# A change to a kernel

A Trainium2 kernel in raw Bass. Each change is traced through the code before it is run; then its result is given, and at the end why.

## The inputs

From the reference program:

~~~python
D_MODEL = 2048
BATCH = 1
SEQ = 256
DEPTH = 1
CHUNK = 64
Q_BLOCK = 128
MIX_WIDTH = D_MODEL
MLA_HEADS = 8
MLA_Q_RANK = 512
MLA_KV_RANK = 256
MLA_NOPE_DIM = 128
MLA_ROPE_DIM = 64
MLA_V_DIM = 128
FOX_HEADS = 8
FOX_HEAD_DIM = 128
D_FF = 5632
MACARON_WEIGHT = 0.5
ROPE_THETA = 10000.0
EPS = 1e-6
N_MOD = 9
FOX_WIDTH = FOX_HEADS * FOX_HEAD_DIM
IN_SIZES = (MLA_Q_RANK, MLA_KV_RANK, MLA_ROPE_DIM, FOX_WIDTH, FOX_WIDTH, FOX_WIDTH, FOX_HEADS)
IN_WIDTH = sum(IN_SIZES)
IN_OFFSETS = tuple(int(v) for v in np.cumsum(IN_SIZES)[:-1])
kernel_name = "hybrid_mla_fox_macaron_adaln_block"
_drawn_inputs = setup_inputs
def setup_inputs(seed: int = 0) -> dict:
    key = jax.random.key(seed)
    ks = jax.random.split(key, 32)
    f32 = jnp.float32
    L, D = DEPTH, D_MODEL
    def w(k, shape, fan_in, mult=1.0):
        return jax.random.normal(k, shape, f32) * (mult * fan_in ** -0.5)
    def gain(k, dim):
        return 1.0 + 0.05 * jax.random.normal(k, (L, dim), f32)
    return {
        "x": jax.random.normal(ks[0], (BATCH, SEQ, D), f32),
        "c": jax.random.normal(ks[1], (BATCH, D), f32),
        "w_ada": w(ks[2], (L, D, N_MOD * D), D, 0.5),
        "b_ada": 0.02 * jax.random.normal(ks[3], (L, N_MOD * D), f32),
        "g_ffn1_pre": gain(ks[4], D),
        "g_ffn1_post": gain(ks[5], D),
        "w1_gate": w(ks[6], (L, D, D_FF), D),
        "w1_up": w(ks[7], (L, D, D_FF), D),
        "w1_down": w(ks[8], (L, D_FF, D), D_FF),
        "g_mix_pre": gain(ks[9], D),
        "g_mix_post": gain(ks[10], D),
        "w_in": w(ks[11], (L, D, IN_WIDTH), D),
        "b_forget": jax.random.uniform(ks[12], (L, FOX_HEADS), f32, 1.0, 4.0),
        "g_q_a": gain(ks[13], MLA_Q_RANK),
        "w_uq": w(ks[14], (L, MLA_Q_RANK, MLA_HEADS * (MLA_NOPE_DIM + MLA_ROPE_DIM)), MLA_Q_RANK),
        "g_kv_a": gain(ks[15], MLA_KV_RANK),
        "w_ukv": w(ks[16], (L, MLA_KV_RANK, MLA_HEADS * (MLA_NOPE_DIM + MLA_V_DIM)), MLA_KV_RANK),
        "w_o": w(ks[17], (L, MIX_WIDTH, D), MIX_WIDTH),
        "g_ffn2_pre": gain(ks[18], D),
        "g_ffn2_post": gain(ks[19], D),
        "w2_gate": w(ks[20], (L, D, D_FF), D),
        "w2_up": w(ks[21], (L, D, D_FF), D),
        "w2_down": w(ks[22], (L, D_FF, D), D_FF),
    }
def setup_inputs(seed=0):
    import zlib
    import numpy as np
    out = dict(_drawn_inputs(seed))
    spreads = {}
    factors = {'g_ffn1_pre': 5.306,
     'g_ffn1_post': 6.992,
     'g_mix_pre': 3.447,
     'g_mix_post': 3.882,
     'g_q_a': 8.0,
     'g_kv_a': 6.447,
     'g_ffn2_pre': 5.647,
     'g_ffn2_post': 8.0}
    for name, (base, spread) in spreads.items():
        noise = np.random.default_rng([zlib.crc32(name.encode()), seed]).standard_normal(out[name].shape)
        drawn = base * np.exp(spread * noise) if base else spread * noise
        out[name] = __import__('jax').numpy.asarray(drawn.astype(out[name].dtype))
    for name, factor in factors.items():
        out[name] = (out[name] * factor).astype(out[name].dtype)
    return out
~~~

## The kernel

This version passes the check below. Parts that the changes do not touch are left out, as marked.

~~~python
from contextlib import ExitStack
import numpy as np
import concourse.bass as bass
from concourse import mybir
F32 = mybir.dt.float32
F32R = mybir.dt.float32r
BF16 = mybir.dt.bfloat16
ALU = mybir.AluOpType
ACT = mybir.ActivationFunctionType
AX_X = mybir.AxisListType.X
P = 128
SEQ = 256
TT = SEQ // P
D = 2048
KD = D // P
FF = 5632
Q_RANK, KV_RANK = 512, 256
NOPE, ROPE, DV = 128, 64, 128
# ... lines 19 to 21 left out
N_MOD = 9
IN_WIDTH = Q_RANK + KV_RANK + ROPE + 3 * HEADS * P + HEADS
NB = 512
FB = FF // NB
DB = D // NB
# ... lines 27 to 30 left out
C_ID, C_TRI, C_ONE = 0, P, 2 * P
C_COS, C_SIN = 3 * P, 3 * P + TT * ROPE // 2
C_ALL = 3 * P + TT * ROPE
G_PRE = {"ffn1": 144, "mix": 176, "ffn2": 208}
# ... lines 35 to 42 left out
OPEN = 8
OPEN_FF = OPEN // 2
WOVEN = "WW" + 44 * "AW" + 2 * "AAW"
def pattern(n_w, ada_after):
    seq = []
    for u in range(n_w):
        seq.append(("W", u))
        for _ in range(ada_after.count(u)):
            seq.append(("A", sum(k == "A" for k, _ in seq)))
    return seq
def woven(text):
    return [(kind, text[:n].count(kind)) for n, kind in enumerate(text)]
class Block:
    def __init__(self, at, seq, products, slot0=None):
        self.r, self.w, self.a, self.g, self.m = at["r"], at["w"], at["a"], at["g"], at["m"]
        self.seq = seq
        self.nw = sum(k == "W" for k, _ in seq)
        self.na = len(seq) - self.nw
        at["r"] += len(seq)
        at["w"] += self.nw
        self.w_end = at["w"]
        at["a"] += self.na
        at["g"] += products
        self.slot0 = slot0
        assert slot0 is not None or self.na % 8 == 0
        self.sums = [q for q in range(N_MOD * DB) if self.a <= 8 * q + 7 < at["a"]]
        self.slots = [self.slot_of(8 * q - self.a) for q in self.sums]
        at["m"] += bool(self.sums)
    def r_of(self, u):
        return self.r + self.seq.index(("W", u))
    def r_sums(self):
        return self.r + self.seq.index(("A", 8 * self.sums[-1] + 7 - self.a)) + 1
    def quarter(self, u):
        return (self.a + u) // 8, (self.a + u) % 8
    def slot_of(self, u):
        return u // 8 if self.slot0 is None else (self.quarter(u)[0] - self.slot0) % 2
def make_plan():
    at = dict(r=0, w=0, a=0, g=0, m=0)
    pl = {}
    pl["pre"] = [Block(at, woven(WOVEN.count("W") * "W"), 3 * OPEN)]
    at["a"] += 2 * KD * DB // 2
    gu_ada = pattern(16, [4, 5, 7, 8, 10, 11, 13, 14])
    gu = pattern(16, [])
# ... lines 86 to 96 stand in the diff
    pl["uq"] = [Block(at, pattern(2, []), 1) for _ in range(3)]
    pl["ukv"] = [Block(at, pattern(1, []), 1) for _ in range(4)]
    wo_q = at["a"] // 8
    pl["wo"] = [Block(at, pattern(8, after), 1, wo_q)
                for after in ([5, 6, 7, 7], [1, 3, 4, 5, 6, 7], [1, 3, 4, 5, 6, 7], [])]
# ... lines 102 to 104 left out
    order = [kind for blocks in sorted(pl.values(), key=lambda v: v[0].r) for b in blocks for kind, _ in b.seq]
    assert len(order) == at["r"]
    tp, owner = {}, []
    def fills(name, n, by):
# ... lines 109 to 120 stand in the diff
            fills("qr", 2, "v")
            fills("pt", 2 * HEADS, "a")
            fills("gatemix", 4, "a")
    taken = [(o, owner[:n + 1].count(o)) for n, o in enumerate(owner)]
    return pl, tp, taken, order
def build(nc, A, const, out):
    pl, tp, taken, order = make_plan()
    ctx = ExitStack()
    with ctx:
        def sb(name, shape, dt=F32):
            return ctx.enter_context(nc.sbuf_tensor(name, shape, dt))
        def sem(name):
            return ctx.enter_context(nc.semaphore(name))
        mod = sb("mod", [P, N_MOD * KD])
        a_col = sb("a_col", [P, KD])
# ... lines 136 to 139 left out
        with nc.sbuf_tensor("raw", [P, RING, 2, NB], F32) as raw:
# ... lines 141 to 147 left out
        tmp = sb("tmp", [P, 2, NB])
        h_hi = sb("h_hi", [P, KD, SEQ], F32R)
        h_lo = sb("h_lo", [P, KD, SEQ], F32R)
        with ExitStack() as mix:
            def mx(name, shape, dt=F32):
                return mix.enter_context(nc.sbuf_tensor(name, shape, dt))
# ... lines 154 to 169 left out
        with ExitStack() as start:
            start_acc = start.enter_context(nc.sbuf_tensor("start_acc", [P, 2, 2, NB], F32))
            start.enter_context(nc.sbuf_tensor("start_gap", [P, 8 * chunk], F32))
            part = [start.enter_context(nc.sbuf_tensor("part0", [P, OPEN_FF, TT, NB], F32))]
            start_raw = start.enter_context(nc.sbuf_tensor("start_raw", [P, START_RING, 2, NB], F32))
            part.append(start.enter_context(nc.sbuf_tensor("part1", [P, OPEN_FF, TT, NB], F32)))
# ... lines 176 to 184 left out
        rstd = sb("rstd", [P, TT])
# ... lines 186 to 190 left out
        ident = cst[:, C_ID:C_ID + P]
        tri = cst[:, C_TRI:C_TRI + P]
        ones = cst[:, C_ONE:C_ONE + P]
        gate_mix = v_mla[:, :, :].rearrange("p t n -> p (t n)")
        q_rope = y[:, :, D - HEADS * ROPE:D]
        gate_ffn = y[:, 1, :]
# ... lines 197 to 200 left out
        pair = [ctx.enter_context(nc.psum_tensor(f"pair{i}", [P, TT, NB], F32)) for i in range(2)]
        tps = ctx.enter_context(nc.psum_tensor("tps", [P, 2, NB], F32))
        mps = ctx.enter_context(nc.psum_tensor("mps", [P, 2, NB], F32))
# ... lines 204 to 212 left out
        w_used = sem("w_used")
        evac = [sem(f"evac{i}") for i in range(2)]
        t_full = sem("t_full")
        t_taken = {"v": sem("t_taken_v"), "a": sem("t_taken_a")}
        t_hi = sem("t_hi")
        h_ready = sem("h_ready")
        sum_ready = sem("sum_ready")
        mod_ready = sem("mod_ready")
        gate_ready = sem("gate_ready")
        half_used = sem("half_used")
        sq_ready = sem("sq_ready")
# ... lines 224 to 228 left out
        xn_ready = sem("xn_ready")
        xn_ready_a = sem("xn_ready_a")
        cols_full = sem("cols_full")
        setup = sem("setup")
# ... lines 233 to 238 stand in the diff
        start_sum = sem("start_sum")
        forget_landed = sem("forget_landed")
        rot_ready = sem("rot_ready")
        fz_v = sem("fz_v")
# ... lines 243 to 260 left out
        N_X0, N_Y1, N_X1, N_QA, N_KV, N_YM, N_XM, N_Y2 = 0, 1, 3, 4, 5, 6, 8, 9
        SQ = {N_Y1: 0, N_QA: 8, N_KV: 10, N_YM: 12, N_Y2: 20}
        XSQ = {N_X0: 0, N_X1: 4, N_XM: 8}
        XN = {"ffn1": 0, "mix": DB, "ffn2": 2 * DB}
        HR = {"ffn1": 0, "mix": 8, "qa": 16, "kv": 18, "ffn2": 19}
        TH = {}
        n_th = 0
        for k, n in (("mod1", 8), ("hid1", 2 * FB), ("modmix", 8), ("qa", 2), ("kv", 1), ("mod2", 8), ("hid2", 2 * FB)):
            TH[k] = n_th
            n_th += n
# ... lines 271 to 281 stand in the diff
            return part[v % OPEN // OPEN_FF][:, v % OPEN_FF]
        block = ctx.enter_context(nc.Block())
        @block.sync
        def _(sp):
            ada = A["w_ada"].rearrange("(p j) n -> p j n", j=KD)
            def load(r, src, n=NB, i=0, per=0, per_w=0, more=None):
                if r >= RING:
                    before = r - RING
                    assert not per or order[before:r] == order[before + per:r + per]
                    if order[before] == "W":
                        sp.wait_ge(w_used, plus(order[:before + 1].count("W"), i, per_w))
                    else:
                        sp.wait_ge(raw_used, plus(before + 1, i, per))
                sp.dma_start(raw[:, r % RING, :, 0:n], src).then_inc(raw_landed[r % RING], 16)
                if more is not None:
                    sp.dma_start(raw[:, r % RING, :, n:n + more.shape[2]], more).then_inc(raw_landed[r % RING], 16)
            def stream(b, unit, i=0, per=0, per_w=0, per_q=0):
                for n, (kind, u) in enumerate(b.seq):
                    if kind == "W":
                        src, cols, more = unit(u)
# ... lines 302 to 309 left out
            def gate_up(gate, up, cb):
                g, v = unit_of(gate, NB, cb * NB), unit_of(up, NB, cb * NB)
                return lambda u: g(u) if u < 8 else v(u - 8)
            both = A["w_ada"].rearrange("(p j) (v n) -> p j v n", j=KD, n=D)
            def start_unit(w):
                turn, at, half = w // (2 * OPEN), w // 2 % OPEN, w % 2
# ... lines 316 to 340 left out
            for f, gu, down in (("1", "gu1", "down1"), ("2", "gu2", "down2")):
# ... lines 342 to 359 left out
                for b in range(8):
                    if b == 1:
# ... lines 362 to 365 left out
                        for part in range(4):
                            src = rows[0:32] if part < 3 else rows[96:128]
# ... lines 368 to 374 left out
                def load_heads(b, part):
                    for u in range(b.nw):
                        src, heads, width = part(u)
# ... lines 378 to 402 left out
        def _(act):
            def hi_unit(b, u, i=0, per=0, per_w=0, n=NB):
                r, w = b.r_of(u), b.w + u
                act.wait_ge(raw_landed[r % RING], landed(r, i, per))
                if per or w >= HI_RING:
                    act.wait_ge(w_used, plus(w - HI_RING + 1, i, per_w))
                nc.scalar.activation(w_hi[:, w % HI_RING, :, 0:n], raw[:, r % RING, :, 0:n], ACT.Copy).then_inc(hi_ready, 1)
            def square_x(k, n):
# ... lines 411 to 415 left out
                act.drain()
# ... lines 417 to 420 left out
            def normalise(k, tiles=(1,)):
                act.wait_ge(ref_ready, k + 1)
                for h in range(DB):
                    c = slice(h * NB, (h + 1) * NB)
                    for t in tiles:
                        nc.scalar.activation(y[:, t, c], x[:, t, c], ACT.Copy,
                                             scale=rstd[:, t:t + 1]).then_inc(xn_ready_a if t else xn_ready, 1)
            def root(k, t=slice(0, TT)):
                act.wait_ge(ms_ready, k + 1)
                nc.scalar.activation(rstd[:, t], inv_ms[:, t], ACT.Sqrt).then_inc(rstd_ready, 1)
            def hi_piece(cp, dst):
                nc.scalar.activation(dst[:, 2 * cp:2 * cp + 2, :],
                                     tmp[:, cp % 2, :].rearrange("p (c t) -> p c t", c=2),
                                     ACT.Copy).then_inc(t_hi, 1)
            def hi_mod(name, cp, dst):
                act.wait_ge(t_taken["v"], taken[tp[name] + cp][1])
# ... lines 437 to 461 stand in the diff
                if t_prev is not None:
                    act.wait_ge(t_full, plus(t_prev, i, per_t))
                for t in range(TT):
                    ins = nc.scalar.activation(s[:, t, :], pair[b.g % 2][:, t, :], ACT.Silu)
                ins.then_inc(evac[b.g % 2], 1)
            def hi_hid(t0, c0, i=0, per_t=0):
                for k in range(2):
                    act.wait_ge(t_full, plus(t0 + k + 1, i, per_t))
# ... lines 470 to 472 left out
            def gate_row(dst, t0, j0, n):
                for j in range(n):
                    act.wait_ge(t_full, t0 + j + 1)
                    nc.scalar.activation(dst[:, (j0 + j) * NB:(j0 + j + 1) * NB], tps[:, (t0 + j) % 2, :],
                                         ACT.Copy).then_inc(t_taken["a"], 1)
            def square_y(b, k, blk):
                act.wait_ge(w_used, b.w_end)
                act.drain()
# ... lines 481 to 483 left out
            def branch_end(b, k_y, half, k_x=None, following=None):
                warm_root()
                for t in range(TT):
                    if t == 0:
                        act.wait_ge(half_used, half)
                    else:
                        act.wait_ge(w_used, b.w_end)
                    act.drain()
                    nc.scalar.activation(s[:, t, :], pair[b.g % 2][:, t, :], ACT.Square,
                                         accum_out=ssq[:, t, DB - 1:DB]).then_inc(sq_ready, 1)
                    root(k_y + t, slice(t, t + 1))
                    if k_x is not None and t == 0:
                        hi_unit(following, 0)
                        hi_unit(following, 1)
                        square_x(k_x, 0)
# ... lines 499 to 505 stand in the diff
            act.dma_start(c_col[:, 0, :], A["c"].rearrange("o (p j) -> (o p) j", j=KD)).then_inc(c_landed, 16)
            act.dma_start(cst[:], const["cst"]).then_inc(small_landed, 16)
            act.dma_start(y[:, 0, 2 * P:4 * P], const["masks"]).then_inc(small_landed, 16)
            act.dma_start(y[:, 0, 0:P], A["b_ada"].rearrange("(r c) -> r c", c=P)[0:P, :]).then_inc(small_landed, 16)
            act.dma_start(y[0:N_MOD * KD - P, 0, P:2 * P],
                          A["b_ada"].rearrange("(r c) -> r c", c=P)[P:, :]).then_inc(small_landed, 16)
            act.dma_start(y[N_MOD * KD - P:G_QA - P, 0, P:2 * P], const["gains"]).then_inc(small_landed, 16)
# ... lines 513 to 521 left out
            def start_hi(w):
                b, u = start_weight(w)
                hi_unit(b, u)
            def put_back(v):
                act.drain()
                for t in range(TT):
# ... lines 528 to 536 stand in the diff
                turn, at = v // OPEN, v % OPEN
                if v < 4 * OPEN - 2:
                    start_hi(2 * v + 4)
                    start_hi(2 * v + 5)
                if turn < 3:
                    act.wait_ge(w_used, 2 * v + 2)
                    for t in range(TT):
                        ins = nc.scalar.activation(partial(v)[:, t, :], pair[v % 2][:, t, :], ACT.Copy)
                    ins.then_inc(evac[v % 2], 1)
                elif at % 2 == 0:
                    t0 = tp["hid1"] + at
                    if at:
                        hi_hid(t0 - 2, (at // 2 - 1) * 4)
                    silu(pl["gu1"][at // 2], t_prev=t0 if at else None, w=2)
                elif v < 4 * OPEN - 2:
                    act.wait_ge(evac[v % 2], v // 2 + 1)
                if OPEN <= v + 2 < 4 * OPEN:
# ... lines 554 to 560 stand in the diff
                    normalise(N_XM)
                    modulate("mod2", HR["ffn2"], 6, first)
                    for u in range(8, 16):
                        if u == 12:
                            silu(first)
                        hi_unit(first, u)
                for start, count in RUNS[gu]:
                    b, t0 = pl[gu][start], tp["hid" + f] + 2 * (start - 1)
# ... lines 569 to 580 left out
                k_y = N_Y1 if f == "1" else N_Y2
# ... lines 582 to 591 left out
                win = pl["win"]
# ... lines 593 to 635 left out
                uq, ukv, wo = pl["uq"], pl["ukv"], pl["wo"]
# ... lines 637 to 654 left out
                for n in range(1, N_ATT + 6):
# ... lines 656 to 661 left out
                    if m < N_ATT:
# ... lines 663 to 668 left out
                        for t in range(TT):
                            k0, k1 = (0, P) if t == 0 else (P, 3 * P)
                            ins = nc.scalar.activation(prob[:, m % 4, k0:k1], bank[:, k0:k1], ACT.Exp,
                                                       bias=nbias[:, m % 2, t:t + 1], scale=-1.0,
# ... lines 673 to 694 left out
        def _(dve):
            def lo_unit(b, u, i=0, per=0, per_w=0, n=NB):
                r, w = b.r_of(u), b.w + u
                dve.wait_ge(hi_ready, plus(w + 1, i, per_w))
                nc.vector.tensor_tensor(w_lo[:, r % RING, :, 0:n], raw[:, r % RING, :, 0:n],
                                        w_hi[:, w % HI_RING, :, 0:n], ALU.subtract).then_inc(raw_used, 1)
# ... lines 701 to 727 left out
            def run(b, tasks=None, i=0, per=0, per_w=0, start=0, stop=None, n=NB, before=None):
                a = b.seq.index(("W", start)) if start else 0
                z = b.seq.index(("W", stop)) if stop else len(b.seq)
                for at in range(a, z):
                    kind, u = b.seq[at]
                    if kind == "A":
                        ada_unit(b, at, u, i, per)
                        continue
                    if before is not None:
                        before(u)
                    if tasks and u in tasks:
                        tasks[u]()
                    lo_unit(b, u, i, per, per_w, n)
            def mod_columns(b, i=0, per_q=0):
                k, c0 = DB * len(b.sums), plus(DB * b.sums[0], i, DB * per_q)
                dve.wait_ge(sum_ready, plus(b.m + 1, i, int(per_q > 0)))
                for j in range(len(b.sums)):
                    nc.vector.tensor_reduce(ada_sum[:, j * DB:(j + 1) * DB],
                                            mps[:, j, :].rearrange("p (c k) -> p c k", c=DB), AX_X, ALU.add)
                dve.drain()
                nc.vector.tensor_tensor(mod[:, bass.ds(c0, k)], ada_sum[:, 0:k], col[:, bass.ds(c0, k)],
                                        ALU.add).then_inc(mod_ready, 1)
            def power(k, width, columns, t=slice(0, TT)):
# ... lines 751 to 755 left out
                if columns > 1:
                    nc.vector.tensor_reduce(ms[:, t], ssq[:, t, 0:columns], AX_X, ALU.add)
                    dve.drain()
# ... lines 759 to 761 left out
                dve.drain()
                nc.vector.reciprocal(inv_ms[:, t], ms[:, t]).then_inc(ms_ready, 1)
            def refine(k, t=slice(0, TT)):
                dve.wait_ge(rstd_ready, k + 1)
                r, v, m = rstd[:, t], newton[:, t], ms[:, t]
                nc.vector.scalar_tensor_tensor(v, r, -0.5, r, ALU.mult, ALU.mult)
                dve.drain()
                nc.vector.tensor_tensor(v, v, m, ALU.mult)
# ... lines 770 to 780 stand in the diff
                                        tmp[:, cp % 2, :].rearrange("p (c t) -> p c t", c=2),
                                        dst_hi[:, 2 * cp:2 * cp + 2, :], ALU.subtract).then_inc(h_ready, 1)
            def scale_piece(t0, cp, gain, shift):
                dve.drain()
                dve.wait_ge(t_full, t0 + cp + 1)
                for c in range(2):
                    k, half = 2 * cp + c, slice(c * SEQ, (c + 1) * SEQ)
                    out, bank = tmp[:, cp % 2, half], tps[:, (t0 + cp) % 2, half]
                    if shift is None:
                        ins = nc.vector.tensor_scalar(out, bank, gain[:, k:k + 1], None, ALU.mult)
                    else:
                        ins = nc.vector.tensor_scalar(out, bank, gain[:, k:k + 1], shift[:, k:k + 1],
                                                      ALU.mult, ALU.add)
# ... lines 794 to 821 stand in the diff
                dve.drain()
                return mod[:, v * KD:(v + 1) * KD]
            def gate_columns(v, post, weight):
                nc.vector.scalar_tensor_tensor(g_col[:], mod[:, v * KD:(v + 1) * KD], weight,
                                               col[:, post:post + KD], ALU.mult, ALU.mult).then_inc(gate_ready, 1)
            def hidden(b, i=0, per_w=0, per_g=0):
                g = b.g + 1
                dve.wait_ge(evac[b.g % 2], plus(b.g // 2 + 1, i, per_g))
                dve.wait_ge(w_used, plus(b.w_end, i, per_w))
                for t in range(TT):
                    ins = nc.vector.tensor_tensor(s[:, t, :], s[:, t, :], pair[g % 2][:, t, :], ALU.mult)
                ins.then_inc(evac[g % 2], 1)
            def lo_hid(t0, th0, c0, i=0, per_t=0):
                for k in range(2):
                    dve.wait_ge(t_hi, plus(th0 + k + 1, i, per_t))
                    nc.vector.tensor_tensor(hid_lo[:, bass.ds(c0 + 2 * k, 2), :],
                                            tps[:, (t0 + k) % 2, :].rearrange("p (c t) -> p c t", c=2),
                                            hid_hi[:, bass.ds(c0 + 2 * k, 2), :],
                                            ALU.subtract).then_inc(t_taken["v"], 1)
            def evac_y(b, k, blk, gate, gate_fill, tiles=range(TT)):
                dve.wait_ge(t_taken["a"], taken[gate_fill][1])
                c = slice(blk * NB, (blk + 1) * NB)
                for t in tiles:
                    dve.wait_ge(sq_ready, SQ[k] + 2 * blk + t + 1)
# ... lines 846 to 863 stand in the diff
                dve.wait_ge(small_landed, SMALL)
                nc.vector.tensor_copy(msk[:, 0, :], ident)
                nc.vector.tensor_scalar(msk[:, 1:3, :], y[:, 0, 2 * P:4 * P].rearrange("p (m q) -> p m q", m=2),
                                        -1.0, None, ALU.mult)
                dve.wait_ge(cols_full, 1)
                nc.vector.tensor_copy(col[:], mps[:, 1, 0:V_ROWS]).then_inc(setup, 1)
# ... lines 870 to 910 left out
                if n:
                    lo_hid(tp["hid1"] + 2 * (n - 1), TH["hid1"] + 2 * (n - 1), 4 * (n - 1))
            for f, gu, down in (("1", "gu1", "down1"), ("2", "gu2", "down2")):
                first, th = pl[gu][0], TH["hid" + f]
# ... lines 915 to 923 stand in the diff
                    with dve.Fori(0, count) as i:
                        def last_block():
                            hidden(before, i, 16, 1)
                            if before.sums and (b.sums or count == 1):
# ... lines 928 to 931 left out
                b0, last = pl[down][0], pl[gu][-1]
                dve.drain()
# ... lines 934 to 940 left out
                k_y = N_Y1 if f == "1" else N_Y2
                fills = [tp["gate" + f] + j for j in range(DB)]
                for n, b in enumerate(pl[down]):
                    def last_down(n=n):
                        if n:
                            evac_y(pl[down][n - 1], k_y, n - 1, gate_ffn, fills[n - 1])
                            if pl[down][n - 1].sums:
# ... lines 948 to 961 stand in the diff
                    refine(N_QA)
                    for t in range(TT):
                        ins = nc.vector.tensor_scalar(y[:, t, 0:Q_RANK], pair[b.g % 2][:, t, :], rstd[:, t:t + 1],
                                                      None, ALU.mult)
                    ins.then_inc(evac[b.g % 2], 1)
                def take_kv():
# ... lines 968 to 977 left out
                    ins.then_inc(evac[b.g % 2], 1)
                    dve.drain()
# ... lines 980 to 991 left out
                half = ROPE // 2
                cos = cst[:, C_COS:C_COS + TT * half].rearrange("p (t e) -> p t e", t=TT)
                sin = cst[:, C_SIN:C_SIN + TT * half].rearrange("p (t e) -> p t e", t=TT)
                def copy_fill(n, dst, rows=P, width=2):
                    dve.wait_ge(t_full, n + 1)
                    src = tps[0:rows, n % 2, 0:width * SEQ]
                    if width > 1:
                        src = src.rearrange("p (c t) -> p c t", c=width)
# ... lines 1000 to 1063 left out
                uq, ukv, wo = pl["uq"], pl["ukv"], pl["wo"]
# ... lines 1065 to 1114 left out
                lo_unit(wo[0], 4)
                for n, b in enumerate(wo):
                    tasks = {}
                    if n:
                        if wo[n - 1].sums:
# ... lines 1120 to 1126 stand in the diff
                w, r = b.w + u, b.r_of(u)
                for kk in range(2):
                    o = pair[g % 2][:, t, 0:n]
                    hi = lhs_hi[:, k0 + kk, t * P:(t + 1) * P]
                    lo = lhs_lo[:, k0 + kk, t * P:(t + 1) * P]
# ... lines 1132 to 1136 left out
            def unit(b, u, lhs_hi, lhs_lo, k0, g, first, last, i=0, per=0, per_w=0, n=NB, added=False):
# ... lines 1138 to 1140 left out
                ins.then_inc(w_used, 1)
            def turned_unit(b, u, rhs_hi, rhs_lo, k0, g, first, last):
                w, r = b.w + u, b.r_of(u)
                pe.wait_ge(raw_used, r + 1)
                for kk in range(2):
                    hi, lo = rhs_hi[:, k0 + kk, :], rhs_lo[:, k0 + kk, :]
# ... lines 1147 to 1155 left out
            def skewed_units(b, lhs_hi, lhs_lo, chunk_of, i=0, per=0):
                for t in range(TT):
                    for u in range(b.nw - 4, b.nw):
# ... lines 1159 to 1161 left out
                        if t:
                            ins.then_inc(w_used, 1)
                    if t == 0:
                        ins.then_inc(half_used, 1)
            def bank_free(g, i=0, per_g=0):
                if per_g or g >= 2:
                    pe.wait_ge(evac[g % 2], plus(g // 2, i, per_g))
            def fill_free(n):
                if n >= 2:
                    who, count = taken[n - 2]
                    pe.wait_ge(t_taken[who], count)
            def transposes(n, parts, free=True):
                if free:
                    fill_free(n)
                for k, src in enumerate(parts):
                    rows = src.shape[1]
                    ins = nc.tensor.transpose(tps[0:rows, n % 2, k * P:(k + 1) * P], src, ident)
                ins.then_inc(t_full, 1)
            def turn_x(n, k, cp):
                if cp % 2 == 0:
# ... lines 1182 to 1191 stand in the diff
            def start_tile(tile, j, first, last):
                column = ones[:, 0:1] if j is None else c_col[:, 1, j:j + 1]
                for k in range(2 * DB):
                    c = slice((k % 4) * P, (k % 4 + 1) * P)
# ... lines 1196 to 1199 left out
            def start_columns(e):
                pe.wait_ge(start_used, by_dve(KD * (e + 1)))
                if e:
                    pe.wait_ge(gain_ready, e)
# ... lines 1204 to 1210 left out
            def sum_columns(b, i=0, per=0, per_m=0):
                pe.wait_ge(raw_used, plus(b.r_sums(), i, per))
                if per_m or b.m:
                    pe.wait_ge(mod_ready, plus(b.m, i, per_m))
                for k in range(DB * len(b.sums)):
                    c = slice((k % 4) * P, (k % 4 + 1) * P)
                    ins = nc.tensor.transpose(mps[:, k // 4, c], acc[:, b.slots[k // 4], c], ident)
                ins.then_inc(sum_ready, 1)
# ... lines 1219 to 1222 left out
            def gate_up(b, i=0, per=0, per_w=0, per_g=0, ready=None, after=None, ahead=None):
                for u in range(16):
                    if ahead is not None:
                        ahead(u)
                    g = b.g + u // 8
                    if u % 8 == 0:
                        bank_free(g, i, per_g)
                    if ready is not None and u < 8:
                        pe.wait_ge(h_ready, ready + u + 1)
                    unit(b, u, h_hi, h_lo, 2 * (u % 8), g, u % 8 == 0, u % 8 == 7, i, per, per_w)
                    if after is not None and u == 2:
                        after()
# ... lines 1235 to 1250 left out
            for v in range(4 * OPEN):
# ... lines 1252 to 1256 left out
                for half in range(2):
                    b, u = start_weight(2 * v + half)
                    if at == 0:
                        pe.wait_ge(h_ready, HR["ffn1"] + 2 * turn + half + 1)
# ... lines 1261 to 1266 left out
                if turn == 3 and at % 2 == 0 and at:
                    pe.wait_ge(evac[1], v // 2)
                    turn_s(tp["hid1"] + at - 2)
            sum_columns(pl["gu1"][OPEN_FF - 1])
            for f, gu, down in (("1", "gu1", "down1"), ("2", "gu2", "down2")):
# ... lines 1272 to 1278 stand in the diff
                    before, b, at = pl[gu][start - 1], pl[gu][start], 2 * (start - 1)
                    with pe.Fori(0, count) as i:
                        def turn_last():
                            pe.wait_ge(evac[(before.g + 1) % 2], (before.g + 1) // 2 + 1 + i)
                            pe.wait_ge(t_taken["v"], by_v + at + i * 2)
# ... lines 1284 to 1287 left out
                last = pl[gu][-1]
                gate_rows("ffn" + f, tp["gate" + f])
                pe.wait_ge(evac[(last.g + 1) % 2], (last.g + 1) // 2 + 1)
                turn_s(tp["hidlast" + f])
                who, count = taken[tp["hidlast" + f] + 1]
                for n, b in enumerate(pl[down]):
                    bank_free(b.g)
                    for u in range(18 if n == DB - 1 else 22):
# ... lines 1296 to 1305 stand in the diff
                for n, b in enumerate(win):
# ... lines 1307 to 1313 stand in the diff
                        else:
                            unit(b, u, h_hi, h_lo, 2 * u, b.g, u == 0, u == 7,
                                 n=KV_RANK + ROPE + HEADS if n == 1 else NB)
                        if n and u == (7 if n <= 3 else 5):
                            prev = win[n - 1]
                            if n <= 2:
                                pe.wait_ge(evac[prev.g % 2], prev.g // 2 + 1)
# ... lines 1321 to 1338 left out
                uq, ukv, wo = pl["uq"], pl["ukv"], pl["wo"]
# ... lines 1340 to 1393 left out
                wo = pl["wo"]
# ... lines 1395 to 1398 left out
                for n in range(N_ATT + 5):
                    if n < N_ATT:
                        if n == 2:
                            pe.wait_ge(evac[ukv[3].g % 2], ukv[3].g // 2 + 1)
                        if n == HEADS:
                            who, count = taken[tp["qr"] + 1]
# ... lines 1405 to 1440 left out
    half = ROPE // 2
    inv = np.float32(10000.0) ** (-np.arange(half, dtype=np.float32) / np.float32(half))
    ang = np.arange(SEQ, dtype=np.float32)[:, None] * inv[None, :].astype(np.float32)
    for at, f in ((C_COS, np.cos), (C_SIN, np.sin)):
# ... lines 1445 to 1476 left out
~~~

## The check

Each version is built for the chip and then run in the instruction-level simulator with its race detector on. The run must end, and the outputs must be finite and agree with the reference within bounds. A version can fail by a data race, a semaphore race, a deadlock, NaN or inf, wrong values, a read of memory that it has not written, or a refusal by the build. The simulator fills memory that was never written with NaN and refuses most reads of bytes that still belong to an earlier tile. The race detector takes semaphore waits and drains, with what follows from them, as order. Queue order serves between TensorE's matmuls and transposes, except in the row-tile case below; on another engine it does not order a compute instruction's write after an earlier compute instruction's read, whatever the distance. It also counts as data races, when nothing orders them, two engines on one PSUM bank and 32-partition quadrant, reads included; two matmuls from different row tiles of one tiling mode into one bank and quadrant; and two Pool instructions in which different Q7 cores both read or both write the same 16 partitions, the cores being counted from each operand's start partition. A wait on an engine's compute instruction covers its earlier compute instructions. Most reads of SBUF or PSUM bytes last written under another tensor's name are refused, padding included.

## Change 1, to the kernel above

~~~diff
--- before.py
+++ after.py
@@ -86,11 +86,11 @@
     gu_ada0 = pattern(16, list(range(8, 16)))
     open_q = at["a"] // 8
     pl["gu1"] = [Block(at, woven(text), 2, open_q) for text in ("WWAWAW", "WWAWAW", "WWAWWA", "WWAWAW")]
-    pl["gu1"] += [Block(at, gu_ada, 2) for b in range(OPEN_FF, FB - 2)]
+    pl["gu1"] += [Block(at, gu_ada, 2) for b in range(OPEN_FF, FB - 4)]
     more_q = at["a"] // 8 - 1
-    gu_more = [1, 3, 4, 5, 7, 8, 9, 11, 12, 13, 14, 15]
-    pl["gu1"] += [Block(at, pattern(16, gu_more), 2, more_q) for b in range(2)]
-    pl["down1"] = [Block(at, pattern(22, list(range(4, 20))), 1) for n in range(DB)]
+    gu_more = [4, 5, 6, 7, 8, 9, 10, 11, 12, 13, 14, 15]
+    pl["gu1"] += [Block(at, pattern(16, gu_more), 2, more_q) for b in range(4)]
+    pl["down1"] = [Block(at, pattern(22, list(range(4, 20 if n < DB - 1 else 12))), 1) for n in range(DB)]
     win_q = at["a"] // 8
     win_ada = [[6, 7]] + 4 * [[1, 3, 5, 6, 7]] + 3 * [[1, 3, 4, 5, 6, 7]]
     pl["win"] = [Block(at, pattern(8, after), 1, win_q) for after in win_ada]
@@ -109,12 +109,12 @@
         tp[name] = len(owner)
         owner.extend((by * n)[:n])
     for f in ("1", "2"):
-        fills("mod" + f, 8, "a" if f == "1" else "va")
+        fills("mod" + f, 8 if f == "1" else 4, "a" if f == "1" else "va")
         fills("hid" + f, 2 * (FB - 1), "v")
         fills("gate" + f, 4, "a")
         fills("hidlast" + f, 2, "v")
         if f == "1":
-            fills("modmix", 8, "va")
+            fills("modmix", 4, "va")
             fills("qa", 2, "v")
             fills("kv", 1, "v")
             fills("kpe", 1, "v")
@@ -233,6 +233,8 @@
         c_ready = sem("c_ready")
         gain_ready = sem("gain_ready")
         restored = sem("restored")
+        turned = sem("turned")
+        scaled = {"v": sem("scaled_v"), "a": sem("scaled_a")}
         start_landed = [sem(f"start_landed{i}") for i in range(START_RING)]
         start_used = sem("start_used")
         start_turned = sem("start_turned")
@@ -271,11 +273,30 @@
         XB = D // 2
         GATE = {"ffn1": 0, "mix": 1, "ffn2": 2}
         N_ATT = 2 * HEADS
-        RUNS = {"gu1": ((OPEN_FF, FB - 2 - OPEN_FF), (FB - 2, 1), (FB - 1, 1)), "gu2": ((1, 1), (2, 2), (4, 1), (5, FB - 5))}
+        RUNS = {"gu1": ((OPEN_FF, FB - 4 - OPEN_FF), (FB - 4, 1), (FB - 3, 1), (FB - 2, 1), (FB - 1, 1)), "gu2": ((1, 1), (2, 2), (4, 1), (5, FB - 5))}
         def start_weight(w):
             for b in pl["pre"] + pl["gu1"]:
                 if w < b.w_end:
                     return b, w - b.w
+        FIRST = {"modmix": pl["win"][0], "mod2": pl["gu2"][0]}
+        TURNED = {"modmix": 0, "mod2": 4}
+        def piece_bank(name, cp):
+            if cp in (2, 3):
+                return mps[:, cp - 2, :]
+            if cp in (4, 5):
+                return pair[(FIRST[name].g + 1) % 2][:, cp - 4, :]
+            return tps[:, fill_of(name, cp) % 2, :]
+        def fill_of(name, cp):
+            return tp[name] + (cp if cp < 2 or name == "mod1" else cp - 4)
+        def piece_full(name, cp):
+            if 2 <= cp < 6:
+                return turned, TURNED[name] + cp - 1
+            return t_full, fill_of(name, cp) + 1
+        def piece_scaled(name, cp):
+            who = "va"[cp % 2]
+            if 2 <= cp < 6:
+                return scaled[who], TURNED[name] // 2 + cp // 2
+            return t_taken[who], taken[fill_of(name, cp)][1]
         def by_dve(n):
             return n - sum(k < n for k in BY_PE)
         def partial(v):
@@ -437,25 +458,34 @@
                 hi_piece(cp, dst)
             def modulate(name, h0, v, b):
                 for cp in range(8):
-                    if cp >= 4:
-                        hi_unit(b, cp)
-                    modulate_piece(cp, name, h0, v)
-            def modulate_piece(cp, name, h0, v):
-                t0 = tp[name]
-                if taken[t0 + cp][0] == "a":
+                    act_piece(cp, name, h0, v)
+                    if cp in (2, 3, 5, 7):
+                        hi_unit(b, {2: 3, 3: 4, 5: 5, 7: 6}[cp])
+                hi_unit(b, 7)
+            def act_piece(cp, name, h0, v):
+                if cp % 2:
                     if cp > 1:
                         act.wait_ge(h_ready, h0 + cp - 1)
-                    act.wait_ge(t_full, t0 + cp + 1)
-                    if name == "mod1":
-                        act.wait_ge(gain_ready, cp // 2 + 1)
+                    act.wait_ge(*piece_full(name, cp))
                     for c in range(2):
                         k, half = 2 * cp + c, slice(c * SEQ, (c + 1) * SEQ)
-                        ins = nc.scalar.activation(tmp[:, cp % 2, half], tps[:, (t0 + cp) % 2, half], ACT.Identity,
+                        ins = nc.scalar.activation(tmp[:, cp % 2, half], piece_bank(name, cp)[:, half], ACT.Identity,
                                                    bias=mod[:, v * KD + k:v * KD + k + 1], scale=a_col[:, k:k + 1])
-                    ins.then_inc(t_taken["a"], 1)
-                    act.wait_ge(t_taken["a"], taken[t0 + cp][1])
-                else:
-                    act.wait_ge(t_taken["v"], taken[t0 + cp][1])
+                    ins.then_inc(piece_scaled(name, cp)[0], 1)
+                act.wait_ge(*piece_scaled(name, cp))
+                hi_piece(cp, h_hi)
+            def modulate_piece(cp, h0, v):
+                t0 = tp["mod1"]
+                if cp > 1:
+                    act.wait_ge(h_ready, h0 + cp - 1)
+                act.wait_ge(t_full, t0 + cp + 1)
+                act.wait_ge(gain_ready, cp // 2 + 1)
+                for c in range(2):
+                    k, half = 2 * cp + c, slice(c * SEQ, (c + 1) * SEQ)
+                    ins = nc.scalar.activation(tmp[:, cp % 2, half], tps[:, (t0 + cp) % 2, half], ACT.Identity,
+                                               bias=mod[:, v * KD + k:v * KD + k + 1], scale=a_col[:, k:k + 1])
+                ins.then_inc(t_taken["a"], 1)
+                act.wait_ge(t_taken["a"], taken[t0 + cp][1])
                 hi_piece(cp, h_hi)
             def silu(b, i=0, per_w=0, per_g=0, t_prev=None, per_t=0, w=8):
                 act.wait_ge(w_used, plus(b.w + w, i, per_w))
@@ -499,7 +529,6 @@
                 if k_x is not None:
                     square_x(k_x, 1)
                     hi_unit(following, 2)
-                    hi_unit(following, 3)
                     square_x(k_x, 2)
                     square_x(k_x, 3)
                     root(k_x)
@@ -528,9 +557,9 @@
                     ins = nc.scalar.activation(pair[v % 2][:, t, :], partial(v)[:, t, :], ACT.Copy)
                 ins.then_inc(restored, 1)
             start_hi(0)
-            modulate_piece(0, "mod1", HR["ffn1"], 0)
+            modulate_piece(0, HR["ffn1"], 0)
             start_hi(1)
-            modulate_piece(1, "mod1", HR["ffn1"], 0)
+            modulate_piece(1, HR["ffn1"], 0)
             start_hi(2)
             start_hi(3)
             for v in range(4 * OPEN):
@@ -554,7 +583,7 @@
                     put_back(v + 2)
                 if turn < 3 and at == OPEN - 2:
                     for cp in (2 * turn + 2, 2 * turn + 3):
-                        modulate_piece(cp, "mod1", HR["ffn1"], 0)
+                        modulate_piece(cp, HR["ffn1"], 0)
             for f, gu, down in (("1", "gu1", "down1"), ("2", "gu2", "down2")):
                 first = pl[gu][0]
                 if f == "2":
@@ -770,11 +799,9 @@
                 dve.drain()
                 nc.vector.scalar_tensor_tensor(r, v, 1.5, r, ALU.add, ALU.mult).then_inc(ref_ready, 1)
                 dve.drain()
-            def normalise_tile0(k):
-                refine(k)
-                for h in range(DB):
-                    c = slice(h * NB, (h + 1) * NB)
-                    nc.vector.tensor_scalar(y[:, 0, c], x[:, 0, c], rstd[:, 0:1], None, ALU.mult).then_inc(xn_ready, 1)
+            def normalise_tile0(h):
+                c = slice(h * NB, (h + 1) * NB)
+                nc.vector.tensor_scalar(y[:, 0, c], x[:, 0, c], rstd[:, 0:1], None, ALU.mult).then_inc(xn_ready, 1)
             def lo_piece(th, cp, dst_hi, dst_lo):
                 dve.wait_ge(t_hi, TH[th] + cp + 1)
                 nc.vector.tensor_tensor(dst_lo[:, 2 * cp:2 * cp + 2, :],
@@ -794,28 +821,39 @@
                 ins.then_inc(t_taken["v"], 1)
             def modulate(name, shift, b):
                 def scale(cp):
-                    scale_piece(tp[name], cp, a_col, shift)
+                    dve.drain()
+                    dve.wait_ge(*piece_full(name, cp))
+                    for c in range(2):
+                        k, half = 2 * cp + c, slice(c * SEQ, (c + 1) * SEQ)
+                        ins = nc.vector.tensor_scalar(tmp[:, cp % 2, half], piece_bank(name, cp)[:, half],
+                                                      a_col[:, k:k + 1], shift[:, k:k + 1], ALU.mult, ALU.add)
+                    ins.then_inc(piece_scaled(name, cp)[0], 1)
                 def lo(cp):
                     lo_piece(name, cp, h_hi, h_lo)
                 def weights(u):
                     run(b, start=u, stop=u + 1)
+                for h in range(DB - 1):
+                    normalise_tile0(h)
                 scale(0)
+                normalise_tile0(DB - 1)
                 lo(0)
                 scale(2)
                 lo(1)
+                weights(1)
+                lo(2)
                 weights(2)
-                lo(2)
+                lo(3)
+                scale(4)
                 weights(3)
-                scale(4)
-                lo(3)
                 lo(4)
                 weights(4)
                 scale(6)
                 lo(5)
+                weights(5)
                 lo(6)
-                weights(5)
+                weights(6)
                 lo(7)
-                run(b, start=6)
+                run(b, start=7)
             def gain_columns(v, pre):
                 nc.vector.scalar_tensor_tensor(a_col[:], mod[:, (v + 1) * KD:(v + 2) * KD], 1.0,
                                                col[:, pre:pre + KD], ALU.add, ALU.mult)
@@ -846,18 +884,26 @@
                     ins = nc.vector.tensor_tensor(y[:, t, c], pair[b.g % 2][:, t, :], gate[:, c], ALU.mult)
                 if t == TT - 1:
                     ins.then_inc(evac[b.g % 2], 1)
-            def branch_end(b, k, gate, gate_fill, following=None):
+            def branch_end(b, k, half, gate, gate_fill, following=None):
+                dve.wait_ge(t_taken["a"], taken[gate_fill][1])
+                last = slice((DB - 1) * NB, DB * NB)
                 for t in range(TT):
                     of_t = slice(t, t + 1)
+                    if t == 0:
+                        dve.wait_ge(half_used, half)
+                    else:
+                        dve.wait_ge(w_used, b.w_end)
+                    ins = nc.vector.tensor_tensor(y[:, t, last], pair[b.g % 2][:, t, :], gate[:, last], ALU.mult)
+                    if t == TT - 1:
+                        ins.then_inc(evac[b.g % 2], 1)
                     power(k + t, D, DB, of_t)
-                    evac_y(b, k, DB - 1, gate, gate_fill, [t])
                     refine(k + t, of_t)
                     for h in range(2):
                         c = slice(h * XB, (h + 1) * XB)
                         nc.vector.scalar_tensor_tensor(x[:, t, c], y[:, t, c], rstd[:, of_t], x[:, t, c],
                                                        ALU.mult, ALU.add).then_inc(x_ready, 1)
-                    if following is not None:
-                        lo_unit(following, t)
+                if following is not None:
+                    lo_unit(following, 0)
             pre = pl["pre"][0]
             dve.wait_ge(c_ready, 1)
             def small_tiles():
@@ -915,9 +961,7 @@
                 pre_v = 0 if f == "1" else 6
                 if f == "2":
                     power(N_XM, D, 2)
-                    normalise_tile0(N_XM)
-                    dve.drain()
-                    shift = gain_columns(6, G_PRE["ffn2"])
+                    refine(N_XM)
                     modulate("mod2", shift, first)
                 for start, count in RUNS[gu]:
                     before, b, at = pl[gu][start - 1], pl[gu][start], 2 * (start - 1)
@@ -948,14 +992,15 @@
                                 mod_columns(pl[down][n - 1])
                     run(b, {4: last_down}, start=2 if n == 0 else 0)
                 if f == "2":
-                    branch_end(pl[down][-1], k_y, gate_ffn, fills[-1])
+                    branch_end(pl[down][-1], k_y, 3, gate_ffn, fills[-1])
                     break
-                branch_end(pl[down][-1], k_y, gate_ffn, fills[-1], pl["win"][0])
+                mod_columns(pl[down][-1])
+                dve.drain()
+                shift = gain_columns(3, G_PRE["mix"])
+                branch_end(pl[down][-1], k_y, 1, gate_ffn, fills[-1], pl["win"][0])
                 win = pl["win"]
-                mod_columns(pl["down1"][-1])
                 power(N_X1, D, 2)
-                normalise_tile0(N_X1)
-                shift = gain_columns(3, G_PRE["mix"])
+                refine(N_X1)
                 modulate("modmix", shift, win[0])
                 def take_qa():
                     b = win[0]
@@ -1120,7 +1165,8 @@
                             tasks[3] = lambda ada=wo[n - 1]: mod_columns(ada)
                         tasks[4] = lambda n=n: evac_y(wo[n - 1], N_YM, n - 1, gate_mix, tp["gatemix"] + n - 1)
                     run(b, tasks, start=5 if n == 0 else 0)
-                branch_end(wo[-1], N_YM, gate_mix, tp["gatemix"] + DB - 1, pl["gu2"][0])
+                shift = gain_columns(6, G_PRE["ffn2"])
+                branch_end(wo[-1], N_YM, 2, gate_mix, tp["gatemix"] + DB - 1, pl["gu2"][0])
         @block.tensor
         def _(pe):
             def tile_products(b, u, t, lhs_hi, lhs_lo, k0, g, first, last, n=NB, added=False):
@@ -1182,10 +1228,22 @@
                     pe.wait_ge(xn_ready, k + 1 + cp // 2)
                     pe.wait_ge(xn_ready_a, k + 1 + cp // 2)
                 transposes(n + cp, [y[:, t, c * P:(c + 1) * P] for c in (2 * cp, 2 * cp + 1) for t in range(TT)])
-            def turn_ahead(n, k, u):
-                for cp in ((0, 1, 2) if u == 0 else (u + 2,)):
-                    if cp < 8:
-                        turn_x(n, k, cp)
+            def turn_ahead(name, k, u, m):
+                for cp in ((0, 1, 2, 3, 4), (5, 6), (7,))[u] if u < 3 else ():
+                    if not 2 <= cp < 6:
+                        turn_x(fill_of(name, cp) - cp, k, cp)
+                        continue
+                    if cp % 2 == 0:
+                        pe.wait_ge(xn_ready, k + 1 + cp // 2)
+                        pe.wait_ge(xn_ready_a, k + 1 + cp // 2)
+                    if cp == 2:
+                        pe.wait_ge(mod_ready, m)
+                    if cp == 4:
+                        bank_free(FIRST[name].g + 1)
+                    parts = [y[:, t, c * P:(c + 1) * P] for c in (2 * cp, 2 * cp + 1) for t in range(TT)]
+                    for n, src in enumerate(parts):
+                        ins = nc.tensor.transpose(piece_bank(name, cp)[:, n * P:(n + 1) * P], src, ident)
+                    ins.then_inc(turned, 1)
             def turn_s(n, free=True):
                 for k in range(2):
                     transposes(n + k, [s[:, t, c * P:(c + 1) * P] for c in (2 * k, 2 * k + 1) for t in range(TT)], free)
@@ -1272,7 +1330,7 @@
                 first, t0 = pl[gu][0], tp["hid" + f]
                 by_v = sum(who == "v" for who, _ in taken[:t0])
                 if f == "2":
-                    gate_up(first, ready=HR["ffn2"], ahead=lambda u: turn_ahead(tp["mod2"], XN["ffn2"], u))
+                    gate_up(first, ready=HR["ffn2"], ahead=lambda u: turn_ahead("mod2", XN["ffn2"], u, pl["wo"][2].m + 1))
                     sum_columns(first)
                 pe.wait_ge(t_taken["a"], taken[t0 - 1][1])
                 for start, count in RUNS[gu]:
@@ -1296,10 +1354,10 @@
                         if n == 0 and u == 20:
                             pe.wait_ge(t_taken[who], count)
                         unit(b, u, hid_hi, hid_lo, 2 * u, b.g, u == 0, u == 21)
+                    if b.sums:
+                        sum_columns(b)
                     if n == DB - 1:
                         skewed_units(b, hid_hi, hid_lo, lambda u: 2 * u)
-                    if b.sums:
-                        sum_columns(b)
                 if f == "2":
                     break
                 win = pl["win"]
@@ -1307,7 +1365,7 @@
                     bank_free(b.g)
                     for u in range(8):
                         if n == 0:
-                            turn_ahead(tp["modmix"], XN["mix"], u)
+                            turn_ahead("modmix", XN["mix"], u, pl["down1"][-1].m + 1)
                             pe.wait_ge(h_ready, HR["mix"] + u + 1)
                         if 2 <= n <= 5:
                             turned_unit(b, u, h_hi, h_lo, 2 * u, b.g, u == 0, u == 7)
~~~

### Trace

1. Hunks in order.
- Plan: `gu1` gets three 8-ada and four 12-ada blocks, `gu_more` starts after unit 4, and the last `down1` block has 8 adas. This touches `acc` slots and `mod_ready` counts.
- Fills: `mod2` and `modmix` take 4 `tps` fills, not 8.
- New semaphores `turned` and `scaled`.
- `RUNS` and helpers: pieces 2,3 go to `mps`, and 4,5 to a free `pair`.
- ACT `modulate`/`act_piece`: new order. `modulate_piece` serves `mod1` only.
- ACT `branch_end`: drops `hi_unit(following, 3)`.
- DVE `normalise_tile0`: one column block per call.
- DVE `modulate`: reordered.
- DVE `branch_end`: takes `half`, and reads `pair` directly instead of through `evac_y`.
- DVE callers: `mod_columns` and `gain_columns` move ahead of `branch_end`.
- PE: new `turn_ahead`, and `sum_columns` goes before `skewed_units`.

2. Does the ada count hold? Before `gu1`, `a` = 64, and the four openers bring it to 72. Old: 72+40+24 = 136, then 64 for down gives 200. New: 72+24+48 = 144, then 3*16+8 = 56 gives 200. `win_q` is 25 either way. Blocks with sums: old 1+5+2 and 4, new 1+3+4 and 4, so `m` agrees afterwards.

3. `acc` slots: `more_q` = 96//8-1 = 11. Block 7 (96..107) has q12 in slot 1 and starts q13 in slot 0. Block 8 (108..119) ends q13 in slot 0 and q14 in slot 1. Block 9 starts q15 in slot 0. Could q15 overwrite slot 0 before PE transposes it? `mod_columns(before)` waits for `sum_ready`. Its `run` task index is not printed, but the ada units now start after unit 4, the earliest ada place in `gu_ada` too. Nothing printed contradicts the order. The last pair gives q16 in slot 1 and q17 in slot 0, and `down1[3]` sums q24 alone.

4. `sum_columns` before `skewed_units` on `down1[3]`: it waits for `raw_used` up to the eighth A, which follows unit 11, and for `mod_ready >= b.m`, given by `mod_columns(down[2])` at task 4. Neither depends on units 18..21 being multiplied, so no cycle arises. DVE's moved `mod_columns(pl[down][-1])` then finds its `sum_ready`. `gain_columns(3)` needs v=3,4, that is q12..q19, finished in `down1[0]`.

5. Pieces 2,3 in `mps`: PE waits `mod_ready` at `down1[-1].m + 1`, or `wo[2].m + 1`. wo spans 240..255, so `wo[1]` sums q30 and `wo[2]` sums q31, and `wo[2]` is the last block with sums. The following write, `sum_columns(win[1])`, comes after PE has waited for all eight `h_ready`, each after scaling and `t_hi`. That closes reuse.

6. Pieces 4,5: `win[0].g` = 24+22+4 = 50, so the bank is `pair[1]`. `bank_free(51)` waits `evac[1] >= 25`. Odd products below 51 number 25, the last being g=49, `down1[3]`. The number is reachable.

7. `tps` fills: pieces 0,1,6,7 map to fills 0..3 with takers v,a,v,a, matching DVE on even and ACT on odd pieces. `turned` reaches 4 and 8; `scaled` for piece 2 is 1, piece 4 is 2, then 3 and 4. ACT pieces 3 and 5 give the same numbers.

8. Can the reordered modulation stick? DVE normalises blocks 0..2, which gives `xn_ready` k+3. PE at u=0 turns pieces 0..4, and piece 4 needs k+3. Block 3 comes after `scale(0)`, and pieces 6,7 need k+4. Unit 0 needs only `lo(0)` and weight 0. ACT hi weights run 3 after piece 2, 4 after 3, 5 after 5, 6 and 7 after 7; DVE `weights(3)` follows `lo(3)`, and `weights(6)` follows `lo(6)`. `tmp[:, 0]` is rewritten by `scale(2)` after `lo(0)` and by `scale(4)` after `lo(3)`. No cycle shows.

9. DVE `branch_end`. The removed call `evac_y(b, k, DB - 1, ...)` carried `dve.wait_ge(sq_ready, SQ[k] + 2 * blk + t + 1)` before reading `pair[b.g % 2][:, t, :]`. The new code waits `half_used` for t=0 and `w_used` for t=1, then runs `tensor_tensor(y[:, t, last], pair[b.g % 2][:, t, :], ...)`. The `gate_fill` wait is kept. `power`, whose wait lines are not printed, comes after the multiply.

10. What does ACT do there? It still waits `half_used, half` (or `w_used, b.w_end`), drains, and runs `activation(s[:, t, :], pair[b.g % 2][:, t, :], ACT.Square, ...)`, then increments `sq_ready`. For `down1[3]`, g=49, t=0: both engines are released by the same `half_used >= 1`, and both read all 512 fp32 columns of bank 0 of `pair[1]` on all four quadrants.

11. Is there some other order? For ACT before DVE, the first signal after the square is `sq_ready`, and DVE no longer waits for it, or for a later one, before the read. For DVE before ACT, the signals after the multiply are `evac` (t=1), `ms_ready` and later ones. Before its t=0 square ACT has only `warm_root`, the `half_used` wait and a drain of its own engine; the drain orders nothing on DVE. The pair is unordered. The Trainium skill's PSUM page says ACT and DVE on one bank and quadrant at once raise `PSUM_COLLISION`, read against read included, and that colliding reads mostly return wrong data. The check counts this as a data race.

12. At t=1 both wait for `w_used`. ACT's t=1 square follows `root(k_y)` and so DVE's t=0 multiply, but DVE's t=1 multiply has no wait for the square at t=1. It is the same fault, and it repeats in `wo[3]` and `down2[3]`.

13. Weighing: counts, slots, fills and the modulation order hold on the printed lines. The unordered ACT and DVE reads of one `pair` bank are met first at the end of `down1`, on every schedule, since no semaphore path joins them. The forecast is a data race by PSUM bank conflict.

Verdict before the run: it fails with a data race (chance of passing: 4 in 100).

### Result

The version failed with a data race.

~~~text
PsumBankConflict: PSUM bank conflict (core 0): Activation READ(pair1) and the earlier DVE READ(pair1) both use PSUM bank 2, partitions 0-31, and nothing orders them: the earlier instruction is DVE instruction #702 and engine Activation is only synchronized with DVE instructions through #698.
Prior Instruction I-6020 : DVE TensorTensor wait:S[half_used]>=1 out=[dt.float32@y_set+1536:[[4096, 128], [1, 512]]] in=[dt.float32@pair1_set:[[1024, 128], [1, 512]], dt.float32@y_set+3584:[[4096, 128], [1, 512]]] op=AluOpType.mult 
Current Instruction I-3064 : ACT Activation out=[dt.float32@s_set:[[1024, 128], [1, 512]], dt.float32@ssq_set+3:[[8, 128], [1, 1]]] in=[dt.float32@pair1_set:[[1024, 128], [1, 512]], 0, 1, 0] func=ActivationFunctionType.Square  update:S[sq_ready]++1
~~~

## Trying a fix

Steps 9 to 12 found it: DVE #702 is the t=0 multiply, Activation the square of `pair1`, bank 2. A `sq_ready` wait before each multiply restores their order. Separately, moved `gain_columns(6)` reads `mod` from `mod_columns(wo[2])` without the drain `down1` has, so one is added.

~~~diff
--- before.py
+++ after.py
@@ -894,4 +894,5 @@
                     else:
                         dve.wait_ge(w_used, b.w_end)
+                    dve.wait_ge(sq_ready, SQ[k] + 2 * (DB - 1) + t + 1)
                     ins = nc.vector.tensor_tensor(y[:, t, last], pair[b.g % 2][:, t, :], gate[:, last], ALU.mult)
                     if t == TT - 1:
@@ -1166,4 +1167,5 @@
                         tasks[4] = lambda n=n: evac_y(wo[n - 1], N_YM, n - 1, gate_mix, tp["gatemix"] + n - 1)
                     run(b, tasks, start=5 if n == 0 else 0)
+                dve.drain()
                 shift = gain_columns(6, G_PRE["ffn2"])
                 branch_end(wo[-1], N_YM, 2, gate_mix, tp["gatemix"] + DB - 1, pl["gu2"][0])
~~~

For `down1` the waits are 7 and 8, the counts the two last squares supply; all three branches share the line. ACT raises them before `root` needs DVE, so no cycle arises, and `evac` now follows both squares before `pair1` takes pieces 4 and 5. The remaining risk is a fault hidden in the reordered modulation or in the new `acc` slots, whose task lines are partly unprinted. Chance of passing: 80 in 100.

The patched version passed the check.

The pass confirms the added `sq_ready` waits, though not on a chip. They cure the fault, giving up the overlap of multiply and square; `half_used` and `w_used` waits are now redundant there. The need of the extra drain is unproven. "ACT raises them before `root` needs DVE" is false for 8: the t=1 square follows the t=0 `root`, which DVE's t=0 `power` frees before that wait.

## Why change 1 failed

The deciding rule, two engines on one PSUM bank and quadrant with reads included, is in the check and in the Trainium skill's PSUM page. Before the change, `evac_y` waited for `sq_ready` ahead of its read, so the square had completed. A chip would be harmed too wherever the two reads overlap in time: that page measures a ScalarE read with a VectorE read there as a collision with mostly wrong data.

The trace in hindsight. The forecast was right, and by the real cause. Steps 9 to 11 decided it.

Step 5 is false where it says "The following write, `sum_columns(win[1])`". `win[0]` holds adas 200 and 201, `win[1]` 202 to 206, so q25 (200 to 207) is completed in `win[2]`, and the first such write is `sum_columns(win[2])`. Its words "`wo[2]` is the last block with sums" hold only for the blocks before `gu2`: TensorE calls `sum_columns(first)` for `gu2[0]`, and q32 to q35 are still to be summed after `wo` ends at ada 255. So for `mod2` the next write of `mps` by sums is that call, which also comes after the eight `h_ready` waits.

Step 3 rests partly on an unprinted task index. The failing run confirms the `down1[3]` case at t=0. It stopped before it could test the later repeats named in step 12 or the modulation order; the patched version keeps that order and ran clean.

To carry over. When a helper that reads PSUM is inlined or its read moved earlier, list the waits it carried and look for another engine released by the same semaphore that reads the same bank and quadrant: two reads need an order as well.
